# A change to a kernel

A Trainium2 kernel in raw Bass. Each change is traced through the code before it is run; then its result is given, and at the end why.

## The inputs

From the reference program:

~~~python
D_MODEL = 1024
BATCH = 1
SEQ = 256
DEPTH = 1
GRID_W = 64
CTX_LEN = 256
HEAD_DIM = 64
N_Q_HEADS = 8
N_KV_HEADS = 2
Q_GROUP = N_Q_HEADS // N_KV_HEADS
ATT_Q_W = N_Q_HEADS * HEAD_DIM
ATT_KV_W = N_KV_HEADS * HEAD_DIM
Q_BLOCK = 128
ROPE_THETA = 10000.0
ROPE_AXIS_DIM = HEAD_DIM // 2
HY_W = D_MODEL // 4
HY_ORDER = 2
HY_SHORT = 3
HY_BANDS = 16
HY_EMB = 2 * HY_BANDS + 1
HY_FFN = 64
HY_DECAY_TARGET = 1e-2
HY_DECAY_SHORT_PCT = 0.3
HY_DECAY_LONG_PCT = 1.5
FN_GROUPS = 4
FN_GROUP_W = D_MODEL // 16
FN_W = FN_GROUPS * FN_GROUP_W
MIX_W = ATT_Q_W + HY_W + FN_W
N_BRANCH = 3
OFF_Q = 0
OFF_K = OFF_Q + ATT_Q_W
OFF_V = OFF_K + ATT_KV_W
OFF_HY = OFF_V + ATT_KV_W
OFF_FN = OFF_HY + (HY_ORDER + 1) * HY_W
OFF_GATE = OFF_FN + FN_W
IN_W = OFF_GATE + N_BRANCH * D_MODEL
N_EXPERTS = 16
EXPERT_FF = 2 * D_MODEL
CAPACITY_FACTOR = 2
EPS = 1e-6
DEPTH_2 = 2
PLE_DIM = 256
D_MIX = D_MODEL
MLA_HEADS = 8
MLA_NOPE = 64
MLA_ROPE = 32
MLA_V = 64
Q_LORA = 256
KV_LORA = 128
def setup_inputs(seed=0):
    out = dict(first_inputs(seed))
    for name, value in second_inputs(seed + 1).items():
        if name != "x":
            out[name + "_2"] = value
    return out
def setup_inputs(seed=0):
    import zlib
    import numpy as np
    out = dict(_drawn_inputs(seed))
    spreads = {}
    factors = {'norm1_g': 5.089,
     'norm2_g': 5.782,
     'q_gain': 8.0,
     'k_gain': 8.0,
     'hy_short_b': 6.568,
     'hy_f_b1': 5.246,
     'hy_f_b2': 4.217,
     'hy_f_freq': 8.0,
     'q_norm_2': 7.341,
     'kv_norm_2': 3.752,
     'group_out_norm_2': 3.273}
    for name, (base, spread) in spreads.items():
        noise = np.random.default_rng([zlib.crc32(name.encode()), seed]).standard_normal(out[name].shape)
        drawn = base * np.exp(spread * noise) if base else spread * noise
        out[name] = jnp.asarray(drawn.astype(out[name].dtype))
    for name, factor in factors.items():
        out[name] = (out[name] * factor).astype(out[name].dtype)
    return out
~~~

## The kernel

This version passes the check below. Parts that the changes do not touch are left out, as marked.

~~~python
import math
from contextlib import ExitStack
import numpy as np
import concourse.bass as bass
from concourse import mybir
EPS = 1e-6
TAU = 2.0 * math.pi
C1 = 6.28125
C2 = float(np.float32(round((TAU - C1) * 2.0**21) / 2.0**21))
C3 = float(np.float32(TAU - C1 - C2))
MAGIC = 12582912.0
SLOTS = 6
class Queue:
    def __init__(self, engine, sem, chained):
        self.engine, self.sem, self.chained, self.n, self.seen = engine, sem, chained, 0, {}
    def wait(self, *marks):
        for mark in marks:
# ... lines 18 to 20 left out
    def do(self, fn, *marks, mark=True):
        self.wait(*marks)
        if self.chained:
            self.wait((self.sem, self.n))
        instruction = fn(self.engine)
# ... lines 26 to 30 left out
def program(nc, D, out):
# ... lines 32 to 37 left out
    with ctx:
        scope = [ctx]
        def sb(name, shape, dt=f32):
            return scope[-1].enter_context(nc.sbuf_tensor(name, shape, dt))
# ... lines 42 to 44 left out
        dve = Queue(nc.vector, sem("s_dve"), True)
        act = Queue(nc.scalar, sem("s_act"), True)
        pool = Queue(nc.gpsimd, sem("s_pool"), True)
        s_out = sem("s_out")
        PS = ctx.enter_context(nc.psum_tensor("PS", [128, 8, 512], f32))
        ring = sb("ring", [128, SLOTS, 2048])
        XN = sb("XN", [128, 2, 1024])
        T1 = sb("T1", [128, 1024])
        T2 = sb("T2", [128, 1024])
        SS = sb("SS", [128, 2, 512])
        stat = sb("stat", [128, 96])
# ... lines 56 to 62 left out
        def const(name, t=None):
            d = D[name]
            if t is None:
                t = sb("c_" + name, list(d.shape), d.dtype)
            s = sem("l_" + name)
# ... lines 68 to 100 stand in the diff
            def __init__(self, src, shape):
                self.n = len(items)
                self.src = src
                self.free = None
# ... lines 105 to 107 left out
                self.dst = flat if len(shape) == 1 else flat.rearrange("p (a b) -> p a b", a=shape[0])
                self.ap = self.dst
                self.mark = (s_ring[slot], 16 * (self.n // SLOTS + 1))
                items.append(self)
        def item(name, i, shape=None):
            src = D[name][i]
            return Item(src, list(src.shape[1:]) if shape is None else shape)
        XT = sb("XT", [128, 8, 256])
# ... lines 116 to 126 stand in the diff
        AT = sb("AT", [128, 2, 512])
        def V(fn, *w):
            return dve.do(fn, *w)
        def A(fn, *w):
            return act.do(fn, *w)
        def G(fn, *w):
            return pool.do(fn, *w)
        def mm(o, l, r, start, stop, *w, mark=False, skip=False):
            return pe.do(lambda e: e.matmul(o, l, r, start=start, stop=stop, skip_group_check=skip),
                         *w, mark=mark)
        def tr(o, i, *w, mark=False):
            n = i.shape[0]
            return pe.do(lambda e: e.transpose(o, i, ident[0:n, 0:n]), *w, mark=mark)
        free = [[] for _ in range(8)]
        def take(b):
            pe.wait(*free[b])
            free[b] = []
        def copy(q, o, i, *w):
            if q is act:
                return A(lambda e: e.activation(o, i, ACT.Copy), *w)
            return V(lambda e: e.tensor_copy(o, i), *w)
# ... lines 148 to 156 left out
        def rstd(col, n, width, after, scale=1.0):
# ... lines 158 to 166 left out
        def normalise(src, *w, o=None):
            o = XN if o is None else o
            for m in range(2):
                a = A(lambda e, m=m: e.activation(T1[:, :], src[:, m, :], ACT.Square,
                                                  accum_out=stat[:, m:m + 1]), *w)
            r = rstd(0, 2, 1024, a)
            v = V(lambda e: e.tensor_scalar(o[:, 0, :], src[:, 0, :], stat[:, 0:1], None, ALU.mult), *w)
            a = A(lambda e: e.activation(o[:, 1, :], src[:, 1, :], ACT.Copy, scale=stat[:, 1:2]), r)
            return v, a
        def turned(src, dst, n, banks, marks, sc=None, sh=None, extra=()):
            done = []
            for k0 in range(0, n, 2):
                b = banks[(k0 // 2) % len(banks)]
                take(b)
                ks = range(k0, min(k0 + 2, n))
                for k in ks:
                    for m in range(2):
                        t = tr(PS[:, b, (k % 2) * 256 + m * 128:(k % 2) * 256 + m * 128 + 128],
                               src[:, m, k * 128:k * 128 + 128], l_id, *marks, mark=(k == ks[-1] and m == 1))
                for k in ks:
                    o, i = dst[:, k, :], PS[:, b, (k % 2) * 256:(k % 2) * 256 + 256]
                    q = (dve, act)[(k0 // 2) % 2]
                    if sc is None:
                        d = copy(q, o, i, t, *extra)
                    else:
                        d = affine(q, o, i, sc(k), None if sh is None else sh(k), t, *extra)
                    free[b].append(d)
                done.append(d)
# ... lines 195 to 260 stand in the diff
            take(b)
            for m in range(2):
                for k in range(8):
                    kv_last = mm(PS[:, b, m * 256:m * 256 + 256], src[:, k, m * 128:m * 128 + 128],
                                 it.ap[:, k, :], k == 0, k == 7, it.mark, *mk, mark=(k == 7))
        it.free = kv_last
        take(6)
        take(7)
        wq = [item("wq", 0), item("wq", 1)]
        for m in range(2):
            for k in range(8):
                w = wq[k // 4]
# ... lines 273 to 278 stand in the diff
                                                  src(m), ACT.Square), *w)
                a = V(lambda e, m=m: e.tensor_reduce(stat[:, col + m * nh:col + m * nh + nh],
                                                     T1[:, 0:nh * hd].rearrange("p (h d) -> p h d", h=nh), X, ALU.add), a)
                act.wait(a)
            r = rstd(col, 2 * nh, hd, a, scale)
            for m in range(2):
                V(lambda e, m=m: e.tensor_tensor(
                    o(m), src(m), stat[:, col + m * nh:col + m * nh + nh].unsqueeze(2).to_broadcast([128, nh, hd]),
                    ALU.mult), *w)
                r = V(lambda e, m=m: e.tensor_tensor(
                    o(m), o(m), gain.unsqueeze(1).to_broadcast([128, nh, hd]), ALU.mult), l_small)
            return r
        def rope(o, m, nh, cos2, sin2, first, second, tmp):
            c = cos2.unsqueeze(1)
            s = sin2.unsqueeze(1)
            hd = cos2.shape[-1]
            t = tmp[:, 0:nh * hd].rearrange("p (h d) -> p h d", h=nh)
            V(lambda e: e.tensor_tensor(first(t), second(o), first(s).to_broadcast([128, nh, hd // 2]), ALU.mult))
# ... lines 297 to 302 stand in the diff
        kv_ps = PS[:, 4:6, :].rearrange("p a (m c) -> p (a m) c", m=2)
        vv = VV[:, :, 0:128]
        d_v = V(lambda e: e.tensor_copy(vv, kv_ps[:, :, 128:256]), kv_last)
        k_ps = lambda t: kv_ps[:, t, 0:128].rearrange("p (h d) -> p h d", h=2)
        head_norm(lambda m: k_ps(m), lambda m: kn[:, m], 2, 64, 0, small[:, 64:128], 1.0, kv_last, d_v)
        d_k = head_norm(lambda m: k_ps(2 + m), lambda m: kn[:, 2 + m], 2, 64, 0, small[:, 64:128], 1.0, kv_last)
        dve.wait(l_ropeA)
        for m in range(2):
            d_k = rope(kn[:, m], m, 2, ropeA[:, m, 0, :], ropeA[:, m, 1, :], even, odd, T2)
# ... lines 312 to 314 left out
        d_q = head_norm(q_ps, lambda m: QK[:, m, :, 0:64], 8, 64, 0, small[:, 0:64], 0.125, q_last)
        free[6] += [d_q]
        free[7] += [d_q]
        for m in range(2):
            d_q = rope(QK[:, m, :, 0:64], m, 8, ropeA[:, m, 0, :], ropeA[:, m, 1, :], even, odd, T2)
        def heads_T(src, dst, nh, hd, mark_in, banks=(0, 1)):
            done = []
            for h2 in range(0, nh, 2):
                b = banks[(h2 // 2) % 2]
                take(b)
                for i in range(2):
                    for m in range(2):
                        t = tr(PS[0:hd, b, i * 256 + m * 128:i * 256 + m * 128 + 128], src(m, h2 + i),
                               l_id, mark_in, mark=(i == 1 and m == 1))
                d = copy((dve, act)[(h2 // 2) % 2], dst[0:hd, h2:h2 + 2, :].rearrange("p a b -> p (a b)"),
                         PS[0:hd, b, :], t)
# ... lines 331 to 336 stand in the diff
        take(1)
        for g in range(2):
            for t4 in range(4):
                t = tr(PS[0:64, g, t4 * 128:t4 * 128 + 128], kn[:, t4, g, :], l_id, d_k, mark=(t4 == 3))
            d = copy((dve, act)[g], kt1[:, g, :], PS[0:64, g, :], t)
            free[g].append(d)
# ... lines 343 to 349 stand in the diff
            st = [dict() for _ in range(n)]
            def scores(g):
                hs, m, w = groups[g]
                b = g % 2
                take(b)
                for i, h in enumerate(hs):
                    t = mm(PS[:, b, i * w:i * w + w], q_of(h, m), k_of(h, w), True, True,
                           *ready, mark=(i == len(hs) - 1))
                src = PS[:, b, :]
                nh = len(hs)
                mask = mask_of(m, w)
                if mask is not None:
                    src = SS[:, b, :]
# ... lines 363 to 378 left out
            def turn(g):
# ... lines 380 to 385 left out
                d = copy((dve, act)[b], PT[:, b, :], PS[:, 2 + b, :], t, st[g - 2].get("p") if g > 1 else None)
                free[2 + b].append(d)
                st[g]["c"] = d
            def values(g):
                hs, m, w = groups[g]
                b = g % 2
                for i, h in enumerate(hs):
                    for kt in range(w // 128):
                        t = mm(PS[:, 4 + m, h * 64:h * 64 + 64],
                               PT[:, b, i * w + kt * 128:i * w + kt * 128 + 128], v_of(h, kt),
                               kt == 0, kt == w // 128 - 1, st[g]["c"], mark=True)
                st[g]["p"] = t
# ... lines 398 to 403 stand in the diff
            last = st[n - 1]["p"]
            V(lambda e: e.reciprocal(den[:, :, :], den[:, :, :]), st[n - 1]["e"])
            for m in range(2):
                d = V(lambda e, m=m: e.tensor_tensor(
                    AT[:, m, :].rearrange("p (h d) -> p h d", h=8),
                    PS[:, 4 + m, :].rearrange("p (h d) -> p h d", h=8),
                    den[:, m, :].unsqueeze(2).to_broadcast([128, 8, 64]), ALU.mult), last)
                free[4 + m].append(d)
            return d
        d = attend([([h], m, 512) for h in range(8) for m in range(2)],
# ... lines 414 to 518 stand in the diff
                for k in range(2):
# ... lines 520 to 525 stand in the diff
            ya, yb = v3(PT[:, 0, :]), v3(PT[:, 1, :])
            t1, t2 = v3(SS[:, 0, :]), v3(SS[:, 1, :])
            V(lambda e: e.tensor_tensor(ya, zs[0], hs[0], ALU.mult), t)
            V(lambda e: e.tensor_tensor(t1, zs[1], hs[1], ALU.mult))
            da = V(lambda e: e.tensor_tensor(ya, ya, t1, ALU.subtract))
            V(lambda e: e.tensor_tensor(yb, zs[0], hs[1], ALU.mult))
            V(lambda e: e.tensor_tensor(t2, zs[1], hs[0], ALU.mult))
            db = V(lambda e: e.tensor_tensor(yb, yb, t2, ALU.add))
            free[0].append(db)
            free[1].append(db)
            take(2)
            for m in range(2):
                for i, y in enumerate((ya, yb)):
# ... lines 539 to 544 stand in the diff
                                                 ALU.add), t)
                d = V(lambda e, m=m: e.tensor_tensor(o(m), SS[:, 0, 0:256], gate(m), ALU.mult))
            free[2].append(d)
            return d
        z2 = T1[:, 0:512].rearrange("p (m c) -> p m c", m=2)
        d = long_conv(lambda m: U[:, m, 0:256], lambda m: z2[:, m, :], lambda m: U[:, m, 256:512], 0, *m_u, d_h)
        hyo = AT[:, :, 0:256]
# ... lines 552 to 567 stand in the diff
            take(b)
            for m in range(2):
                t = mm(PS[:, b, :], fx[:, m, c * 128:c * 128 + 128], dft[:, 2 + m, :, :].rearrange("p a b -> p (a b)"),
# ... lines 571 to 595 stand in the diff
            ms = []
            for j, (src, k0, nk) in enumerate(srcs):
                b = 4 + (3 * n + j) % 4
                take(b)
                for i in range(2):
                    for k in range(nk):
                        t = mm(PS[:, b, i * 256:i * 256 + 256], it.ap[:, k0 + k, i * 128:i * 128 + 128],
                               src[:, k, :], k == 0, k == nk - 1, it.mark, *m_att, *m_hy, d_fn, mark=True)
                ms.append((b, t))
            it.free = t
# ... lines 606 to 619 stand in the diff
                b = 4 + 2 * n + m
                take(b)
                for k in range(8):
# ... lines 623 to 636 stand in the diff
        sh2 = lambda k: modT[:, 24 + k, 0:1]
        m_xn = normalise(XR, d_x)
        m_xT = turned(XN, XT, 8, (0, 1, 2, 3), m_xn, sc2, sh2, (m_aff2,))
        take(4)
        for m in range(2):
            for k in range(8):
                t = mm(PS[:, 4, m * 16:m * 16 + 16], XT[:, k, m * 128:m * 128 + 128], wr[:, k, :], k == 0, k == 7,
                       *m_xT, l_wr, mark=(k == 7))
# ... lines 645 to 648 left out
        d = V(lambda e: e.tensor_tensor(aff[:, :, :], lg, r1[:, 0:2].unsqueeze(2).to_broadcast([128, 2, 16]),
                                        ALU.subtract))
# ... lines 651 to 716 left out
        for ex in range(16):
# ... lines 718 to 751 left out
            for c in range(4):
                its = [item("md", (ex * 4 + c) * 2 + p) for p in range(2)]
                for n in range(2):
                    for j in range(4):
                        t = mm(PS[32 * j:32 * j + 32, n, :], PT[:, 0, c * 128 + 32 * j:c * 128 + 32 * j + 32],
                               its[j // 2].ap[:, j % 2, n * 512:n * 512 + 512], c == 0, c == 3,
                               its[j // 2].mark, d, mark=(j == 3), skip=True)
                its[0].free = its[1].free = t
            y = [copy(dve, T1[:, 0:512], PS[:, 0, :], t, prev.get("scatter")),
                 copy(act, T1[:, 512:1024], PS[:, 1, :], t)]
            free[0].append(y[0])
            free[1].append(y[1])
            for m in range(2):
                for n in range(2):
                    t = mm(PS[:, 4 + 2 * m + n, :], PW[:, 0, m * 128:m * 128 + 128], T1[:, n * 512:n * 512 + 512],
                           ex == 0, ex == 15, *y, pw, mark=True, skip=True)
# ... lines 768 to 774 stand in the diff
        m_xn = normalise(XR, d_x, o=XR)
        row = item("rows", 0)
        for m in range(2):
            d_x = V(lambda e, m=m: e.tensor_tensor(XR[:, m, :], XR[:, m, :], row.ap, ALU.mult), row.mark, *m_xn)
        row.free = d_x
        scope.pop().close()
# ... lines 781 to 841 left out
        def add_normed(b0, gain_row, scale, last):
# ... lines 843 to 846 left out
            row = item("rows", gain_row)
# ... lines 848 to 855 left out
        def ffn(lf, gcol, gain_row):
# ... lines 857 to 865 left out
            hm, dn, ready = {}, {}, {}
# ... lines 867 to 914 left out
        def wide_rows(name, l, rd):
            for b in (4, 5, 6, 7):
                take(b)
            for j in range(4):
                c, kh = j // 2, j % 2
# ... lines 920 to 939 left out
        for l in range(2):
# ... lines 941 to 944 left out
            XT2 = sb(f"XT2_{l}", [128, 8, 256])
            KT = XT2
            QT = sb(f"QT_{l}", [128, 8, 256])
            mix = sb(f"mix_{l}", [128, 8, 256])
            VV = sb(f"VV_{l}", [128, 4, 512])
            AT = sb(f"AT_{l}", [128, 2, 512])
            PP = sb(f"PP_{l}", [128, 4, 512])
            PB, PT = PP[:, 0:2, :], PP[:, 2:4, :]
            QK = sb(f"QK_{l}", [128, 2, 8, 96])
# ... lines 954 to 977 left out
            DQ = mix[:, 0:4, :].rearrange("p a b -> p (a b)").rearrange("p (m h d) -> p m h d", m=2, h=8)
            DK = mix[:, 4:8, :].rearrange("p a b -> p (a b)").rearrange("p (m h d) -> p m h d", m=2, h=8)
# ... lines 980 to 1006 left out
            m_qt = heads_T(lambda m, h: QK[:, m, h, :], QT, 8, 96, d_mq, (0, 1))
            it = item("wkvu", l)
            KK = PP[:, :, :].rearrange("p a b -> p (a b)")[:, 0:1536].rearrange("p (m h d) -> p m h d", m=2, h=8)
            for m in range(2):
                for c in range(2):
# ... lines 1012 to 1015 left out
                    src = PS[:, b, :].rearrange("p (h d) -> p h d", h=4)
# ... lines 1017 to 1023 left out
            m_kt = heads_T(lambda m, h: KK[:, m, h, :], KT, 8, 96, d_kk, (2, 3))
            groups = [([0, 1, 2, 3], 0, 128), ([4, 5, 6, 7], 0, 128)] + [([h, h + 1], 1, 256) for h in (0, 2, 4, 6)]
# ... lines 1026 to 1039 left out
            m_qt = heads_T(lambda m, h: DQ[:, m, h, :], QT, 8, 64, d_dqk, (0, 1))
            m_kt = heads_T(lambda m, h: DK[:, m, h, :], KT, 8, 64, d_dqk, (2, 3))
# ... lines 1042 to 1074 left out
            row = item("rows", 4 + 4 * l)
            for m in range(2):
                V(lambda e, m=m: e.scalar_tensor_tensor(T2[:, :], XN[:, m, :], stat[:, m:m + 1], row.ap,
                                                        ALU.mult, ALU.mult), row.mark)
                d_x = V(lambda e, m=m: e.tensor_tensor(XR[:, m, :], XR[:, m, :], T2[:, :], ALU.add))
            row.free = d_x
        sync = Queue(nc.sync, None, False)
        for it in items:
# ... lines 1083 to 1087 left out
            nc.sync.dma_start(it.dst, it.src).then_inc(it.mark[0], 16)
        sync.wait(d_x)
        nc.sync.dma_start(out[0].rearrange("(m p) d -> p m d", p=128), XR[:, :, :]).then_inc(s_out, 16)
        sync.wait((s_out, 16))
def constants():
# ... lines 1093 to 1095 left out
    sel2 = np.zeros((128, 2), f)
    selb = np.zeros((128, 128), f)
# ... lines 1098 to 1102 left out
    row = np.repeat(np.arange(n // 64), 64).astype(np.float64)
# ... lines 1104 to 1111 left out
    pos = np.arange(n, dtype=np.float64)
# ... lines 1113 to 1132 left out
    cd = np.zeros((128, 3, 128))
    for g in range(2):
        s = slice(64 * g, 64 * g + 64)
        cd[s, 0, s] = np.cos(tc) / 128.0
        cd[s, 1, s] = -np.sin(tc) / 128.0
# ... lines 1138 to 1150 left out
def blocks(w, kg, nb):
    K, N = w.shape
    a = w.reshape(K // 128 // kg, kg, 128, N // nb, nb)
    return np.ascontiguousarray(a.transpose(3, 0, 2, 1, 4).reshape(-1, 128, kg, nb))
def cols(v):
    v = v.reshape(-1, 128)
    return np.ascontiguousarray(v.T)
def layout(I):
    d = dict(constants())
    c2 = np.zeros((128, 8, 32), np.float32)
    c2[:, :, 0] = I["c"][0].reshape(8, 128).T
    c2[:, :, 1] = I["c_ctx"].reshape(8, 128).T
    d["c2T"] = c2
    tok = lambda a: np.ascontiguousarray(a.reshape(2, 128, -1).transpose(1, 0, 2))
    d["ctx_t"], d["x_t"] = tok(I["ctx"][0]), tok(I["x"][0])
    d["wmod"] = blocks(I["w_mod"][0], 4, 512)
# ... lines 1167 to 1173 stand in the diff
    w = I["w_in"][0]
    d["wkv"] = blocks(w[:, 512:768], 8, 256)
    d["wq"] = blocks(w[:, 0:512], 4, 512)
    d["why"] = blocks(w[:, 768:1536], 8, 256)
    d["wfn"] = blocks(w[:, 1536:1792], 8, 256)
    d["wgt"] = blocks(w[:, 1792:4864], 8, 256)
    d["wbr"] = blocks(I["w_branch"][0], 8, 256)
    d["wout"] = blocks(I["w_out"][0], 4, 512)
    d["fw1"] = np.ascontiguousarray(I["hy_f_w1"][0])
    d["fw2"] = np.concatenate([I["hy_f_w2"][0], I["hy_f_w3"][0]], axis=1)
    d["fvec"] = np.stack([I["hy_f_b1"][0], I["hy_f_b2"][0], I["hy_f_freq"][0]], axis=1)
    sw = np.concatenate([I["hy_short_w"][0], I["hy_short_b"]], axis=0)
    d["swT"] = np.ascontiguousarray(sw.reshape(4, 6, 128).transpose(2, 1, 0))
# ... lines 1187 to 1217 left out
def kernel(**inputs):
# ... lines 1219 to 1223 left out
    D = {k: nc.dram_tensor(f"in_{k}", a.shape, _mybir.dt.from_np(a.dtype), kind="ExternalInput").ap()
# ... lines 1225 to 1229 left out
~~~

## The check

Each version is built for the chip and then run in the instruction-level simulator with its race detector on. The run must end, and the outputs must be finite and agree with the reference within bounds. A version can fail by a data race, a semaphore race, a deadlock, NaN or inf, wrong values, a read of memory that it has not written, or a refusal by the build. The simulator fills memory that was never written with NaN and refuses most reads of bytes that still belong to an earlier tile.

## Change 1, to the kernel above

~~~diff
--- before.py
+++ after.py
@@ -68,33 +68,39 @@
             nc.scalar.dma_start(t[tuple(slice(None) for _ in d.shape)], d).then_inc(s, 16)
             return t, (s, 16)
         ident, l_id = const("ident")
-        small, l_small = const("small")
-        posi, l_pos = const("pos")
-        invs, l_inv = const("invs")
-        gT, l_gT = const("gT")
-        XR, l_x = const("x_t")
+        small = sb("c_small", [128, 128])
+        posi = sb("c_pos", [128, 2], mybir.dt.int32)
+        invs = sb("c_invs", [128, 48])
+        gT = sb("c_gT", [128, 86])
+        XR = sb("XR", [128, 2, 1024])
         first = ctx.enter_context(ExitStack())
         scope.append(first)
+        feats, l_feats = const("feats")
+        fw1, l_fw1 = const("fw1")
+        fvec, l_fvec = const("fvec")
+        fw2, l_fw2 = const("fw2")
         c2T, l_c2T = const("c2T")
+        sel2, l_sel2 = const("sel2")
+        bmodT, l_bm = const("bmodT")
+        decay, l_decay = const("decay")
+        cd, l_cd = const("cd")
+        dft, l_dft = const("dft")
         mix = sb("mix", [128, 8, 256])
         ctx_t, l_ctx = const("ctx_t", mix[:, :, :].rearrange("p (m a) b -> p m (a b)", m=2))
-        sel2, l_sel2 = const("sel2")
+        l_x = const("x_t", XR)[1]
         selb, l_selb = const("selb")
-        bmodT, l_bm = const("bmodT")
         n1T, l_n1 = const("n1T")
         ropeA, l_ropeA = const("ropeA")
-        feats, l_feats = const("feats")
-        fw1, l_fw1 = const("fw1")
-        fw2, l_fw2 = const("fw2")
-        fvec, l_fvec = const("fvec")
-        decay, l_decay = const("decay")
         swT, l_sw = const("swT")
-        dft, l_dft = const("dft")
         dftT, l_dftT = const("dftT")
-        cd, l_cd = const("cd")
         hyb, l_hyb = const("hyb")
         wr, l_wr = const("wr")
         iota, l_iota = const("iota")
+        small, l_small = const("small", small)
+        posi, l_pos = const("pos", posi)
+        invs, l_inv = const("invs", invs)
+        gT, l_gT = const("gT", gT)
+        HRI = sb("HRI", [128, 2, 2, 512])
         s_ring = [sem(f"s_ring{i}") for i in range(SLOTS)]
         items = []
         class Item:
@@ -116,11 +122,11 @@
         XT2 = sb("XT2", [128, 8, 256])
         modT = sb("modT", [128, 48, 2])
         affA = sb("affA", [128, 8, 4])
-        gB = sb("gB", [128, 1024])
+        gB = sb("gB", [128, 2, 1024])
         big = sb("big", [128, 24 * 256])
         PB = sb("PB", [128, 2, 512])
         PT = sb("PT", [128, 2, 512])
-        QK = big[:, 1536:3072].rearrange("p (m h d) -> p m h d", m=2, h=8)
+        QK = mix[:, 0:6, :].rearrange("p a b -> p (a b)").rearrange("p (m h d) -> p m h d", m=2, h=8)
         QT = sb("QT", [128, 8, 256])
         KT = XT2
         VV = sb("VV", [128, 4, 128])
@@ -195,66 +201,125 @@
             return done[-2:]
         c2s = sb("c2s", [128, 8, 32])
         m_c2 = A(lambda e: e.activation(c2s[:, :, :], c2T[:, :, :], ACT.Silu), l_c2T)
-        ev = PT
         ev_free = [None, None]
         ev_n = 0
-        def mod_rows(n, b):
+        queue = []
+        def fill(n):
+            while n > 0 and queue:
+                if next(queue[0], None) is None:
+                    queue.pop(0)
+                else:
+                    n -= 1
+        def drain():
+            while queue:
+                fill(1)
+        d_mod = {}
+        def mod_work(n, ev, gate=None):
+            nonlocal ev_n
+            b, tb = 6, 7
             take(b)
             for kh in range(2):
                 it = item("wmod", 2 * n + kh)
                 for j in range(4):
-                    last = mm(PS[32 * j:32 * j + 32, b, :], c2s[:, kh * 4 + j, :], it.ap[:, j, :],
-                              kh == 0, kh == 1, m_c2, it.mark, mark=(j == 3), skip=True)
-                it.free = last
-            return last
-        def mod_ev(n, b):
-            nonlocal ev_n
-            last = mod_rows(n, b)
+                    t = mm(PS[32 * j:32 * j + 32, b, :], c2s[:, kh * 4 + j, :], it.ap[:, j, :],
+                           kh == 0, kh == 1, m_c2, it.mark, mark=(j == 3), skip=True)
+                it.free = t
+            yield 1
             i = ev_n % 2
             ev_n += 1
-            d = copy((dve, act)[i], ev[:, i, :], PS[:, b, :], last, ev_free[i])
+            d = copy((dve, act)[i], ev[:, i, :], PS[:, b, :], t, ev_free[i])
             free[b].append(d)
-            return i, d
-        def mod_cols(n, b, tb):
-            i, d = mod_ev(n, b)
+            yield 1
             take(tb)
-            for q in range(4):
-                t = mm(PS[:, tb, 2 * q:2 * q + 2], ev[:, i, q * 128:q * 128 + 128], sel2[:, :],
-                       True, True, d, l_sel2, mark=(q == 3))
+            if gate is None:
+                for q in range(4):
+                    t = mm(PS[:, tb, 2 * q:2 * q + 2], ev[:, i, q * 128:q * 128 + 128], sel2[:, :],
+                           True, True, d, l_sel2, mark=(q == 3))
+                rows = bmodT[:, 4 * n:4 * n + 4].unsqueeze(2).to_broadcast([128, 4, 2])
+                o, x, w = modT[:, 4 * n:4 * n + 4, :], PS[:, tb, 0:8].rearrange("p (a b) -> p a b", b=2), l_bm
+            else:
+                t = mm(PS[:, tb, :], selb[:, :], ev[:, i, :], True, True, d, l_selb, mark=True)
+                bias = item("bmodg", gate * 2 + n % 2)
+                rows, w = bias.ap, bias.mark
+                o, x = gB[:, gate, (n % 2) * 512:(n % 2) * 512 + 512], PS[:, tb, :]
             ev_free[i] = t
-            o = modT[:, 4 * n:4 * n + 4, :]
-            bb = bmodT[:, 4 * n:4 * n + 4].unsqueeze(2).to_broadcast([128, 4, 2])
-            d = V(lambda e: e.tensor_tensor(o, PS[:, tb, 0:8].rearrange("p (a b) -> p a b", b=2), bb, ALU.add),
-                  t, l_bm)
-            free[tb].append(d)
-            return d
-        def mod_bcast(n, b, tb, which):
-            half = n % 2
-            i, d = mod_ev(n, b)
-            take(tb)
-            t = mm(PS[:, tb, :], selb[:, :], ev[:, i, :], True, True, d, l_selb, mark=True)
-            ev_free[i] = t
-            rows = None
-            if half == 0:
-                rows = item("bmodg", which)
-                mod_bcast.rows = rows
-            rows = mod_bcast.rows
-            o = gB[:, half * 512:half * 512 + 512]
-            d = V(lambda e: e.tensor_tensor(o, PS[:, tb, :], rows.ap[:, half * 512:half * 512 + 512], ALU.add),
-                  t, rows.mark)
-            if half == 1:
-                rows.free = d
-            free[tb].append(d)
-            return d
+            yield 1
+            d_mod[n] = V(lambda e: e.tensor_tensor(o, x, rows, ALU.add), t, w)
+            if gate is not None:
+                bias.free = d_mod[n]
+            free[tb].append(d_mod[n])
+        m_ctx = normalise(ctx_t, l_ctx, o=ctx_t)
+        m_xn = normalise(XR, l_x)
         for n in range(4):
-            m_mod = mod_cols(n, n % 2, 2 + n % 2)
-        V(lambda e: e.tensor_scalar(affA[:, :, 0:2], modT[:, 8:16, :], 1.0, None, ALU.add), m_mod)
+            queue.append(mod_work(n, AT))
+        def sine(o, tmp, rows, cols, *w):
+            a, k = o[0:rows, 0:cols], tmp[0:rows, 0:cols]
+            V(lambda e: e.tensor_scalar(k, a, 1.0 / TAU, MAGIC, ALU.mult, ALU.add), *w)
+            V(lambda e: e.tensor_scalar(k, k, -MAGIC, None, ALU.add))
+            for c in (C1, C2, C3):
+                V(lambda e, c=c: e.scalar_tensor_tensor(a, k, -c, a, ALU.mult, ALU.add))
+            return V(lambda e: e.tensor_scalar(a, a, 3.1415925, -3.1415925, ALU.min, ALU.max))
+        take(4)
+        t = mm(PS[0:64, 4, 0:256], fw1[:, :], feats[:, :], True, True, l_fw1, l_feats, mark=True)
+        V(lambda e: e.tensor_scalar(T1[0:64, 0:256], PS[0:64, 4, 0:256], fvec[:, 0:1], fvec[:, 2:3],
+                                    ALU.add, ALU.mult), t, l_fvec)
+        d = sine(T1, T2, 64, 256)
+        fill(2)
+        a = A(lambda e: e.activation(T1[0:64, 0:256], T1[0:64, 0:256], ACT.Sin), d)
+        t = mm(PS[0:64, 4, 256:512], fw2[:, 0:64], T1[0:64, 0:256], True, True, a, l_fw2, mark=True)
+        V(lambda e: e.tensor_scalar(T1[0:64, 0:256], PS[0:64, 4, 256:512], fvec[:, 1:2], fvec[:, 2:3],
+                                    ALU.add, ALU.mult), t)
+        d = sine(T1, T2, 64, 256)
+        free[4].append(d)
+        fill(2)
+        a = A(lambda e: e.activation(T1[0:64, 0:256], T1[0:64, 0:256], ACT.Sin), d)
+        FF = XT2[:, :, :].rearrange("p a b -> p (a b)").rearrange("p (m s c) -> p m s c", m=2, s=2)
+        for m in range(2):
+            for s in range(2):
+                fill(1)
+                b = 2 * m + s
+                take(b)
+                t = mm(PS[:, b, :], T1[0:64, m * 128:m * 128 + 128], fw2[:, 64 + s * 512:64 + s * 512 + 512],
+                       True, True, a, mark=True)
+                d = V(lambda e, m=m, s=s, b=b: e.tensor_tensor(
+                    FF[:, m, s, :].rearrange("p (o c) -> p o c", o=2),
+                    PS[:, b, :].rearrange("p (o c) -> p o c", o=2),
+                    decay[:, m, s, :].unsqueeze(1).to_broadcast([128, 2, 256]), ALU.mult), t, l_decay)
+                free[b].append(d)
+        take(5)
+        t_abs = [None, None]
+        for m in range(2):
+            for s in range(2):
+                i = (2 * m + s) % 2
+                a = A(lambda e, m=m, s=s, i=i: e.activation(PB[:, i, :], FF[:, m, s, :], ACT.Abs), d, t_abs[i])
+                t = mm(PS[:, 5, :], cd[:, 2, :], PB[:, i, :], m == 0 and s == 0, m == 1 and s == 1,
+                       a, l_cd, mark=True)
+                t_abs[i] = t
+        fill(1)
+        rn = T2[:, 0:512]
+        d_rn = V(lambda e: e.reciprocal(rn, PS[:, 5, :]), t)
+        free[5].append(d_rn)
+        for m in range(2):
+            V(lambda e, m=m: e.tensor_tensor(PT[:, m, :], FF[:, m, 0, :], FF[:, m, 1, :], ALU.add))
+            d = V(lambda e, m=m: e.tensor_tensor(SS[:, m, :], FF[:, m, 0, :], FF[:, m, 1, :], ALU.subtract))
+        HR = HRI[:, 0, :, :]
+        HI = HRI[:, 1, :, :]
+        for i, (src, dst) in enumerate(((PT, HR), (SS, HI))):
+            for k in range(2):
+                b = 2 * i + k
+                take(b)
+                for m in range(2):
+                    t = mm(PS[:, b, :], dft[:, i, m, k * 128:k * 128 + 128], src[:, m, :], m == 0, m == 1,
+                           d, l_dft, mark=True)
+                fill(1)
+                d_h = V(lambda e, k=k, b=b, dst=dst: e.tensor_tensor(dst[:, k, :], PS[:, b, :], rn, ALU.mult), t)
+                free[b].append(d_h)
+        drain()
+        V(lambda e: e.tensor_scalar(affA[:, :, 0:2], modT[:, 8:16, :], 1.0, None, ALU.add), d_mod[3])
         m_affA = V(lambda e: e.tensor_tensor(affA[:, :, 0:2], affA[:, :, 0:2],
                                              n1T[:, 0:8].unsqueeze(2).to_broadcast([128, 8, 2]), ALU.mult), l_n1)
-        marks = normalise(ctx_t, l_ctx)
-        m_cT = turned(XN, XT2, 8, (0, 1), marks, lambda k: affA[:, k, 1:2], lambda k: modT[:, k, 1:2], (m_affA,))
-        marks = normalise(XR, l_x, *m_cT)
-        m_xT = turned(XN, XT, 8, (2, 3), marks, lambda k: affA[:, k, 0:1], lambda k: modT[:, k, 0:1], (m_affA,))
+        m_cT = turned(ctx_t, XT2, 8, (0, 1, 2, 3), m_ctx, lambda k: affA[:, k, 1:2], lambda k: modT[:, k, 1:2], (m_affA,))
+        m_xT = turned(XN, XT, 8, (0, 1, 2, 3), m_xn, lambda k: affA[:, k, 0:1], lambda k: modT[:, k, 0:1], (m_affA,))
         it = item("wkv", 0)
         for half, src, mk in ((0, XT, m_xT), (1, XT2, m_cT)):
             b = 4 + half
@@ -273,6 +338,76 @@
                 q_last = mm(PS[:, 6 + m, :], XT[:, k, m * 128:m * 128 + 128], w.ap[:, k % 4, :],
                             k == 0, k == 7, w.mark, *m_xT, mark=(k == 7))
         wq[0].free = wq[1].free = q_last
+        d_gate = []
+        def gate_work(n):
+            it = item("wgt", n)
+            b = 6 + n % 2
+            take(b)
+            for i in range(2):
+                for k in range(8):
+                    t = mm(PS[:, b, i * 256:i * 256 + 256], it.ap[:, k, i * 128:i * 128 + 128], XT[:, k, :],
+                           k == 0, k == 7, it.mark, *m_xT, mark=(k == 7))
+                    if k == 3 or (k == 7 and i == 0):
+                        yield 1
+            it.free = t
+            yield 1
+            d = copy((dve, act)[n % 2], big[:, n * 512:n * 512 + 512], PS[:, b, :], t)
+            free[b].append(d)
+            d_gate.append(d)
+        HP = XN[:, 0, 0:516].rearrange("p (a b) -> p a b", a=2)
+        HS = XN[:, 1, :].rearrange("p (i a b) -> p i a b", i=2, a=2)
+        U = mix[:, 0:6, :].rearrange("p a b -> p (a b)").rearrange("p (m c) -> p m c", m=2)
+        fx = mix[:, 6:8, :]
+        m_u = []
+        t_u = [None, None]
+        def hy_work(n):
+            it = item("why", n)
+            b = 6 + n % 2
+            take(b)
+            for i in range(2):
+                for k in range(8):
+                    t = mm(PS[:, b, i * 256:i * 256 + 256], it.ap[:, k, i * 128:i * 128 + 128], XT[:, k, :],
+                           k == 0, k == 7, it.mark, mark=(k == 7))
+                    if k == 3 or (k == 7 and i == 0):
+                        yield 1
+            it.free = t
+            yield 1
+            d = copy(dve, HP[:, :, 1:257], PS[:, b, :].rearrange("p (a b) -> p a b", a=2), t, g0)
+            free[b].append(d)
+            for i in range(2):
+                c = 2 * n + i
+                o = HS[:, n % 2, i, :]
+                V(lambda e: e.tensor_scalar(o, HP[:, i, 0:256], swT[:, c, 0:1], swT[:, c, 3:4], ALU.mult, ALU.add),
+                  l_sw, t_u[n % 2])
+                for j in (1, 2):
+                    d = V(lambda e: e.scalar_tensor_tensor(o, HP[:, i, j:j + 256], swT[:, c, j:j + 1], o,
+                                                           ALU.mult, ALU.add))
+            yield 1
+            take(b)
+            for i in range(2):
+                for m in range(2):
+                    t = tr(PS[:, b, m * 256 + i * 128:m * 256 + i * 128 + 128], HS[:, n % 2, i, m * 128:m * 128 + 128],
+                           d, mark=(i == 1 and m == 1))
+            t_u[n % 2] = t
+            yield 1
+            d = copy(act, U[:, :, n * 256:n * 256 + 256], PS[:, b, :].rearrange("p (m c) -> p m c", m=2), t)
+            free[b].append(d)
+            m_u.append(d)
+        d_fx = []
+        def fn_work():
+            it = item("wfn", 0)
+            take(7)
+            for m in range(2):
+                for k in range(8):
+                    t = mm(PS[:, 7, m * 256:m * 256 + 256], XT[:, k, m * 128:m * 128 + 128], it.ap[:, k, :],
+                           k == 0, k == 7, it.mark, mark=(k == 7))
+                    if k == 3 or (k == 7 and m == 0):
+                        yield 1
+            it.free = t
+            yield 1
+            d = copy(act, fx, PS[:, 7, :].rearrange("p (a b) -> p a b", a=2), t)
+            free[7].append(d)
+            d_fx.append(d)
         def head_norm(src, o, nh, hd, col, gain, scale, *w):
             for m in range(2):
                 a = A(lambda e, m=m: e.activation(T1[:, 0:nh * hd].rearrange("p (h d) -> p h d", h=nh),
@@ -297,6 +432,8 @@
             V(lambda e: e.tensor_tensor(second(t), first(o), second(s).to_broadcast([128, nh, hd // 2]), ALU.mult))
             V(lambda e: e.tensor_tensor(o, o, c.to_broadcast([128, nh, hd]), ALU.mult))
             return V(lambda e: e.tensor_tensor(o, o, t, ALU.add))
+        for n in range(2):
+            queue.append(gate_work(n))
         even = lambda a: a[:, :, 0::2]
         odd = lambda a: a[:, :, 1::2]
         kn = SS[:, 0, :].rearrange("p (t h d) -> p t h d", t=4, h=2)
@@ -331,6 +468,7 @@
                 free[b].append(d)
                 done.append(d)
             return done[-2:]
+        drain()
         marks = []
         kt1 = KT[0:64, 0:4, :].rearrange("p (g a) b -> p g (a b)", g=2)
         take(0)
@@ -343,7 +481,18 @@
             marks.append(d)
         m_kt = marks
         m_qt = heads_T(lambda m, h: QK[:, m, h, 0:64], QT, 8, 64, d_q, (2, 3))
-        def attend(groups, q_of, k_of, v_of, mask_of, ready):
+        g0 = G(lambda e: e.memset(HP[:, :, 0:1], 0.0), *m_xT)
+        g0 = G(lambda e: e.memset(HP[:, :, 257:258], 0.0))
+        queue.append(hy_work(0))
+        queue.append(hy_work(1))
+        queue.append(hy_work(2))
+        queue.append(fn_work())
+        ev2 = XT2[:, 4:8, :].rearrange("p (i a) b -> p i (a b)", i=2)
+        for n in range(2, 12):
+            queue.append(gate_work(n))
+            if n < 10:
+                queue.append(mod_work(n + 2, ev2, {4: 0, 5: 0, 10: 1, 11: 1}.get(n + 2)))
+        def attend(groups, q_of, k_of, v_of, mask_of, ready, steps=0):
             take(4)
             take(5)
             n = len(groups)
@@ -398,6 +547,7 @@
             for g in range(n + 1):
                 if g < n:
                     scores(g)
+                fill(steps)
                 if g:
                     turn(g - 1)
                     values(g - 1)
@@ -414,105 +564,9 @@
                    lambda h, m: QT[0:64, h, m * 128:m * 128 + 128],
                    lambda h, w: kt1[:, h // 4, :],
                    lambda h, kt: VV[:, kt, (h // 4) * 64:(h // 4) * 64 + 64],
-                   lambda m, w: None, m_kt + m_qt + [d_v])
+                   lambda m, w: None, m_kt + m_qt + [d_v], 2)
         attT = QT[:, 0:4, :]
         m_att = turned(AT, attT, 4, (0, 1), [d])
-        HP = big[:, 0:6 * 258].rearrange("p (a b) -> p a b", a=6)
-        HS = big[:, 6 * 258:6 * 258 + 6 * 256].rearrange("p (a b) -> p a b", a=6)
-        U = mix[:, 0:6, :].rearrange("p a b -> p (a b)").rearrange("p (m c) -> p m c", m=2)
-        g0 = G(lambda e: e.memset(HP[:, :, 0:1], 0.0), d)
-        g0 = G(lambda e: e.memset(HP[:, :, 257:258], 0.0))
-        for n in range(3):
-            it = item("why", n)
-            b = 2 + n % 2
-            take(b)
-            for i in range(2):
-                for k in range(8):
-                    t = mm(PS[:, b, i * 256:i * 256 + 256], it.ap[:, k, i * 128:i * 128 + 128], XT[:, k, :],
-                           k == 0, k == 7, it.mark, mark=(k == 7))
-            it.free = t
-            d = copy((dve, act)[n % 2], HP[:, 2 * n:2 * n + 2, 1:257],
-                     PS[:, b, :].rearrange("p (a b) -> p a b", a=2), t)
-            free[b].append(d)
-            for i in range(2):
-                c = 2 * n + i
-                V(lambda e, c=c: e.tensor_scalar(HS[:, c, :], HP[:, c, 0:256], swT[:, c, 0:1], swT[:, c, 3:4],
-                                                 ALU.mult, ALU.add), d, g0, l_sw)
-                for j in (1, 2):
-                    d_hs = V(lambda e, c=c, j=j: e.scalar_tensor_tensor(
-                        HS[:, c, :], HP[:, c, j:j + 256], swT[:, c, j:j + 1], HS[:, c, :], ALU.mult, ALU.add))
-        for c in range(6):
-            b = 6 + (c // 2) % 2
-            if c % 2 == 0:
-                take(b)
-            for m in range(2):
-                t = tr(PS[:, b, m * 256 + (c % 2) * 128:m * 256 + (c % 2) * 128 + 128],
-                       HS[:, c, m * 128:m * 128 + 128], d_hs, mark=True)
-            if c % 2:
-                d_u = copy((dve, act)[(c // 2) % 2], U[:, :, (c - 1) * 128:(c + 1) * 128],
-                           PS[:, b, :].rearrange("p (m c) -> p m c", m=2), t)
-                free[b].append(d_u)
-                if c == 1:
-                    m_u = [d_u]
-                else:
-                    m_u.append(d_u)
-        def sine(o, tmp, rows, cols, *w):
-            a, k = o[0:rows, 0:cols], tmp[0:rows, 0:cols]
-            V(lambda e: e.tensor_scalar(k, a, 1.0 / TAU, MAGIC, ALU.mult, ALU.add), *w)
-            V(lambda e: e.tensor_scalar(k, k, -MAGIC, None, ALU.add))
-            for c in (C1, C2, C3):
-                V(lambda e, c=c: e.scalar_tensor_tensor(a, k, -c, a, ALU.mult, ALU.add))
-            return V(lambda e: e.tensor_scalar(a, a, 3.1415925, -3.1415925, ALU.min, ALU.max))
-        take(4)
-        t = mm(PS[0:64, 4, 0:256], fw1[:, :], feats[:, :], True, True, l_fw1, l_feats, mark=True)
-        V(lambda e: e.tensor_scalar(T1[0:64, 0:256], PS[0:64, 4, 0:256], fvec[:, 0:1], fvec[:, 2:3],
-                                    ALU.add, ALU.mult), t, l_fvec)
-        d = sine(T1, T2, 64, 256)
-        a = A(lambda e: e.activation(T1[0:64, 0:256], T1[0:64, 0:256], ACT.Sin), d)
-        t = mm(PS[0:64, 4, 256:512], fw2[:, 0:64], T1[0:64, 0:256], True, True, a, l_fw2, mark=True)
-        V(lambda e: e.tensor_scalar(T1[0:64, 0:256], PS[0:64, 4, 256:512], fvec[:, 1:2], fvec[:, 2:3],
-                                    ALU.add, ALU.mult), t)
-        d = sine(T1, T2, 64, 256)
-        free[4].append(d)
-        a = A(lambda e: e.activation(T1[0:64, 0:256], T1[0:64, 0:256], ACT.Sin), d)
-        FF = XT2[:, :, :].rearrange("p a b -> p (a b)").rearrange("p (m s c) -> p m s c", m=2, s=2)
-        for m in range(2):
-            for s in range(2):
-                b = 2 * m + s
-                take(b)
-                t = mm(PS[:, b, :], T1[0:64, m * 128:m * 128 + 128], fw2[:, 64 + s * 512:64 + s * 512 + 512],
-                       True, True, a, mark=True)
-                d = V(lambda e, m=m, s=s, b=b: e.tensor_tensor(
-                    FF[:, m, s, :].rearrange("p (o c) -> p o c", o=2),
-                    PS[:, b, :].rearrange("p (o c) -> p o c", o=2),
-                    decay[:, m, s, :].unsqueeze(1).to_broadcast([128, 2, 256]), ALU.mult), t, l_decay)
-                free[b].append(d)
-        take(5)
-        t_abs = [None, None]
-        for m in range(2):
-            for s in range(2):
-                i = (2 * m + s) % 2
-                a = A(lambda e, m=m, s=s, i=i: e.activation(PB[:, i, :], FF[:, m, s, :], ACT.Abs), d, t_abs[i])
-                t = mm(PS[:, 5, :], cd[:, 2, :], PB[:, i, :], m == 0 and s == 0, m == 1 and s == 1,
-                       a, l_cd, mark=True)
-                t_abs[i] = t
-        rn = T2[:, 0:512]
-        d_rn = V(lambda e: e.reciprocal(rn, PS[:, 5, :]), t)
-        free[5].append(d_rn)
-        for m in range(2):
-            V(lambda e, m=m: e.tensor_tensor(PT[:, m, :], FF[:, m, 0, :], FF[:, m, 1, :], ALU.add))
-            d = V(lambda e, m=m: e.tensor_tensor(SS[:, m, :], FF[:, m, 0, :], FF[:, m, 1, :], ALU.subtract))
-        HR = XN[:, 0, :].rearrange("p (k c) -> p k c", k=2)
-        HI = XN[:, 1, :].rearrange("p (k c) -> p k c", k=2)
-        for i, (src, dst) in enumerate(((PT, HR), (SS, HI))):
-            for k in range(2):
-                b = 2 * i + k
-                take(b)
-                for m in range(2):
-                    t = mm(PS[:, b, :], dft[:, i, m, k * 128:k * 128 + 128], src[:, m, :], m == 0, m == 1,
-                           d, l_dft, mark=True)
-                d_h = V(lambda e, k=k, b=b, dst=dst: e.tensor_tensor(dst[:, k, :], PS[:, b, :], rn, ALU.mult), t)
-                free[b].append(d_h)
         def long_conv(z, o, gate, order, *w):
             for i in range(2):
                 take(i)
@@ -520,6 +574,7 @@
                     for m in range(2):
                         t = mm(PS[:, i, k * 256:k * 256 + 256], dft[:, i, m, k * 128:k * 128 + 128], z(m),
                                m == 0, m == 1, *w, mark=True)
+            fill(4)
             zs = [PS[:, i, :].rearrange("p (k c) -> p k c", k=2) for i in range(2)]
             hs = [h[:, :, order * 256:order * 256 + 256] for h in (HR, HI)]
             v3 = lambda a: a.rearrange("p (k c) -> p k c", k=2)
@@ -539,6 +594,7 @@
                     for k in range(2):
                         t = mm(PS[:, 2, m * 256:m * 256 + 256], dftT[:, i, k, m * 128:m * 128 + 128], y[:, k, :],
                                i == 0 and k == 0, i == 1 and k == 1, db, l_dftT, mark=True)
+            fill(2)
             for m in range(2):
                 V(lambda e, m=m: e.tensor_tensor(SS[:, 0, 0:256], z(m), hyb[:, order, :], ALU.mult), l_hyb)
                 V(lambda e, m=m: e.tensor_tensor(SS[:, 0, 0:256], SS[:, 0, 0:256], PS[:, 2, m * 256:m * 256 + 256],
@@ -552,16 +608,7 @@
         d = long_conv(lambda m: z2[:, m, :], lambda m: hyo[:, m, :], lambda m: U[:, m, 512:768], 1, d)
         hyT = QT[:, 4:6, :]
         m_hy = turned(hyo, hyT, 2, (0, 1), [d])
-        it = item("wfn", 0)
-        take(3)
-        for m in range(2):
-            for k in range(8):
-                t = mm(PS[:, 3, m * 256:m * 256 + 256], XT[:, k, m * 128:m * 128 + 128], it.ap[:, k, :],
-                       k == 0, k == 7, it.mark, mark=(k == 7))
-        it.free = t
-        fx = PB[:, 0, :].rearrange("p (m c) -> p m c", m=2)
-        d = copy(act, PB[:, 0, :], PS[:, 3, :], t)
-        free[3].append(d)
+        d = d_fx[0]
         f1 = PT
         for c in range(2):
             b = 4 + c
@@ -571,25 +618,15 @@
                        m == 0, m == 1, d, mark=True)
             dd = copy((dve, act)[c], f1[:, c, :], PS[:, b, :], t)
             free[b].append(dd)
-            take(6)
+            if c == 0:
+                take(3)
             for i in range(2):
-                t = mm(PS[:, 6, c * 256:c * 256 + 256], cd[:, i, :], f1[:, c, i * 256:i * 256 + 256],
+                t = mm(PS[:, 3, c * 256:c * 256 + 256], cd[:, i, :], f1[:, c, i * 256:i * 256 + 256],
                        i == 0, i == 1, dd, mark=True)
         fnT = QT[:, 6:8, :]
-        d_fn = V(lambda e: e.tensor_copy(fnT.rearrange("p a b -> p (a b)"), PS[:, 6, :]), t)
-        free[6].append(d_fn)
-        GT = big[:, :].rearrange("p (a b) -> p a b", a=24)
-        for n in range(12):
-            it = item("wgt", n)
-            b = n % 4
-            take(b)
-            for i in range(2):
-                for k in range(8):
-                    t = mm(PS[:, b, i * 256:i * 256 + 256], it.ap[:, k, i * 128:i * 128 + 128], XT[:, k, :],
-                           k == 0, k == 7, it.mark, mark=(k == 7))
-            it.free = t
-            d_g = A(lambda e, n=n, b=b: e.activation(big[:, n * 512:n * 512 + 512], PS[:, b, :], ACT.Sigmoid), t)
-            free[b].append(d_g)
+        d_fn = V(lambda e: e.tensor_copy(fnT.rearrange("p a b -> p (a b)"), PS[:, 3, :]), t)
+        free[3].append(d_fn)
+        drain()
         for n in range(4):
             it = item("wbr", n)
             srcs = ((attT, 0, 4), (hyT, 4, 2), (fnT, 6, 2))
@@ -606,14 +643,13 @@
             o = mix[:, 2 * n:2 * n + 2, :].rearrange("p a b -> p (a b)")
             g = lambda j: big[:, (8 * j + 2 * n) * 256:(8 * j + 2 * n) * 256 + 512]
             for j, (b, t) in enumerate(ms):
+                d_g = A(lambda e: e.activation(g(j), g(j), ACT.Sigmoid), d_gate[4 * j + n])
                 dst = o if j == 0 else T1[:, 0:512]
                 d = V(lambda e, j=j, b=b, dst=dst: e.tensor_tensor(dst, PS[:, b, :], g(j), ALU.mult), t, d_g)
                 free[b].append(d)
                 if j:
                     d = V(lambda e: e.tensor_tensor(o, o, T1[:, 0:512], ALU.add))
         m_mix = d
-        for n in (4, 5):
-            mod_bcast(n, n % 2, 2 + n % 2, 0)
         for n in range(2):
             w2 = [item("wout", 2 * n), item("wout", 2 * n + 1)]
             for m in range(2):
@@ -623,14 +659,10 @@
                     t = mm(PS[:, b, :], mix[:, k, m * 128:m * 128 + 128], w2[k // 4].ap[:, k % 4, :],
                            k == 0, k == 7, w2[k // 4].mark, m_mix, mark=(k == 7))
                 c = slice(n * 512, n * 512 + 512)
-                V(lambda e, b=b, c=c: e.tensor_tensor(T1[:, 0:512], PS[:, b, :], gB[:, c], ALU.mult), t)
+                V(lambda e, b=b, c=c: e.tensor_tensor(T1[:, 0:512], PS[:, b, :], gB[:, 0, c], ALU.mult), t)
                 d_x = V(lambda e, m=m, c=c: e.tensor_tensor(XR[:, m, c], XR[:, m, c], T1[:, 0:512], ALU.add))
                 free[b].append(d_x)
             w2[0].free = w2[1].free = t
-        for n in (6, 7, 8, 9):
-            m_mod = mod_cols(n, n % 2, 2 + n % 2)
-        for n in (10, 11):
-            mod_bcast(n, n % 2, 2 + n % 2, 1)
         V(lambda e: e.tensor_scalar(affA[:, :, 2:3], modT[:, 32:40, 0:1], 1.0, None, ALU.add))
         m_aff2 = V(lambda e: e.tensor_tensor(affA[:, :, 2:3], affA[:, :, 2:3], n1T[:, 8:16].unsqueeze(2), ALU.mult))
         sc2 = lambda k: affA[:, k, 2:3]
@@ -768,7 +800,7 @@
             prev["scatter"] = t
         for m in range(2):
             src = PS[:, 4 + 2 * m:6 + 2 * m, :].rearrange("p a b -> p (a b)")
-            V(lambda e, src=src: e.tensor_tensor(T2[:, :], src, gB[:, :], ALU.mult), t)
+            V(lambda e, src=src: e.tensor_tensor(T2[:, :], src, gB[:, 1, :], ALU.mult), t)
             d_x = V(lambda e, m=m: e.tensor_tensor(XR[:, m, :], XR[:, m, :], T2[:, :], ALU.add))
             free[4 + 2 * m].append(d_x)
             free[5 + 2 * m].append(d_x)
@@ -1167,7 +1199,7 @@
     d["bmodT"] = cols(I["b_mod"][0])
     row = lambda a: np.ascontiguousarray(np.broadcast_to(a[:, None, :], (a.shape[0], 128, a.shape[1])))
     bm = I["b_mod"][0].reshape(6, 1024)
-    d["bmodg"] = row(np.stack([bm[2], bm[5]]))
+    d["bmodg"] = row(bm[[2, 5]].reshape(4, 512))
     d["n1T"] = np.concatenate([cols(I["norm1_g"][0]), cols(I["norm2_g"][0])], axis=1)
     d["small"] = np.ascontiguousarray(np.broadcast_to(
         np.concatenate([I["q_gain"][0], I["k_gain"][0]])[None, :], (128, 128)))
~~~

### Trace

**Step 1. Inventory in diff order.**
- Constants: `small`, `posi`, `invs`, `gT` and `XR` get explicit tensors, and their loads are reordered on the scalar DMA queue. `HRI` [128,2,2,512] is new.
- `gB` grows to [128,2,1024]. `QK` moves from `big` to `mix[:, 0:6]`.
- Modulation becomes the generator `mod_work` (banks 6, 7; ev in `AT` for n=0 to 3, then `ev2`), driven by `queue`, `fill` and `drain`.
- The norms of `ctx_t` (in place) and `XR` move ahead of everything. The Hyena filter moves up (banks 0-5, T1, T2, PB, PT, SS, XT2, HRI).
- New generators: `gate_work` (big), `hy_work` (HP, HS in XN; U in mix) and `fn_work` (fx in `mix[:, 6:8]`).
- `attend` gets `steps`, and `long_conv` gets fills. The old hy, filter, fn and gate blocks go.
- Sigmoid moves into the branch merge. The late mod calls go, `gB` gets an index, and `bmodg` becomes four rows of 512.

**Step 2. Constant loads.** `small = sb("c_small", [128, 128])` is later filled by `const("small", small)`. `XR` is filled by `l_x = const("x_t", XR)[1]`, and its first reader is `normalise(XR, l_x)`, which waits on that mark. `ident` is still loaded before any transpose, and `tr` gets a mark for it through `l_id` in `turned`. These accesses have their loads behind them.

**Step 3. The two norms.** The printed helper, called first with `ctx_t`, gives this sequence:
- ACT: Square m=0 writes `T1` and `stat[:, 0:1]`; Square m=1 writes `T1` and `stat[:, 1:2]`.
- `r = rstd(0, 2, 1024, a)` leaves its result in `stat[:, 0:2]`.
- DVE: `v = V(... tensor_scalar(o[:, 0, :], src[:, 0, :], stat[:, 0:1] ...), *w)`, which reads `stat[:, 0:1]`.
- ACT: `activation(o[:, 1, :], ..., scale=stat[:, 1:2])`, which waits on `r`.

The next call is `normalise(XR, l_x)`. Its first instruction is ACT Square m=0 with `accum_out=stat[:, 0:1]`, and its waits are `*w`, here only `l_x`, plus ACT's chain on `s_act`.

Does anything order that write after the DVE read of `stat[:, 0:1]` in `v`? ACT has seen `r`, but `v` is a different DVE instruction, and the copy waits on `r`, not `v`. The chain covers only ACT's own earlier work. `l_x` is a load issued from the scalar queue at the start and says nothing of DVE. The mark of `v` is in `m_ctx`, first used by `turned(ctx_t, ...)` much later.

The removed code had `normalise(XR, l_x, *m_cT)`. `m_cT` comes from transposes that waited on both norm marks, so it closed this pair. That wait is gone and nothing printed replaces it.

**Step 4. Test against the omitted lines.** The body of `rstd` is left out. Whatever it does happens before `r`, or at least before `v` is issued on DVE, since `v` is added after the call returns. The second `rstd` comes after the second Squares. So neither hidden body can order `v` before the second Square m=0. The omitted lines of `Queue.wait` and `do` handle marks passed in, and no mark of `v` is passed to ACT. In time, DVE would probably finish its 1024 elements during ACT's copy, but that is luck: the Trainium skill says the engines run in parallel and synchronise only through semaphores. The two accesses touch the same four bytes per partition, one of them a write.

**Step 5. Other bytes of the same pair.** `stat[:, 1:2]` is read by the ACT copy and rewritten by ACT, and the chain orders those. `T1` is only ACT's until the filter's DVE write, which comes after the second `rstd` waited for the Squares. `ctx_t` in place: the Squares read before `r`, and the writes follow. Only column 0 stays open.

**Step 6. Modulation and filter.** n=0: bank 6 gets the matmuls, ev slot 0 is written, bank 7 gets four columns, and DVE adds into `modT`. n=1 takes slot 1, and n=2 waits on `ev_free[0]`. For n=3, `drain()` runs before `d_mod[3]` is read. The filter uses banks 0-5, away from 6 and 7. `FF` in XT2 is read by Abs, whose result PE consumes before the context transposes overwrite XT2. Those transposes' marks order both readers.

**Step 7. Aliases.** `QK` over `mix`: its first writer waits on `q_last`, after the `ctx_t` transposes in PE order, and the Trainium skill has matmuls completing in program order. `U` over `QK`: the copy waits on transposes issued after `heads_T` read QK. `HP` in XN: the memset waits on `m_xT`. HP column data is rewritten by DVE, which also reads it. `ev2` is `XT2[:, 4:8]` beside `kt1` in `[:, 0:4]`, so they are disjoint.

**Step 8. Banks and queue.** In attention, scores use banks 0 and 1, turns 2 and 3, and values 4 and 5. Fills use 6 and 7, each through `take`. Only `queue[0]` advances, so ring items are consumed in creation order, with `free` set before the sixth-later item is generated. No wait cycle shows. `long_conv` fills avoid banks 0-2.

**Step 9. Gates.** `g(j)` starts at (8j+2n)·256 = (4j+n)·512, which matches `d_gate[4*j+n]`. Sigmoid is in place, and DVE waits on `d_g`. The `bmodg` pieces index gate·2 + n%2: 4→0, 5→1, 10→2, 11→3, matching the reshape of rows 2 and 5. The SBUF total cannot be formed from the printed lines.

**Step 10. Weighing.** The values and shapes look right. The open item is Step 3: ACT's accumulator write to `stat[:, 0:1]` for XR against DVE's scalar read of it for the context, unordered on every schedule because no semaphore joins them. It comes very early, ahead of anything else suspected. The forecast is a data race report.

Verdict before the run: it fails with a data race (chance of passing: 7 in 100).

### Result

The version failed with a data race.

~~~text
RaceCondition: Single-core race (core 0)
WRITE(stat) without proper synchronization with prior op READ(stat) which is DVE instruction #5, but this WRITE is only synchronized with DVE instructions through #4.
Prior Instruction I-97 : DVE TensorScalarPtr wait:S[s_dve]>=4 out=[dt.float32@mix_set:[[2048, 128], [1, 1024]]] in=[dt.float32@mix_set:[[2048, 128], [1, 1024]], dt.float32@stat_set:[[96, 128], [1, 1]]] op0=AluOpType.mult reverse0=False op1=AluOpType.bypass reverse1=False apply_transpose=False is_tensor_scalar_addr=False is_scalar_tensor_tensor=False is_tensor_tensor_scan=False negate_second_output=False  update:S[s_dve]++1
Current Instruction I-103 : ACT Activation wait:S[s_act]>=4 out=[dt.float32@T1_set:[[1024, 128], [1, 1024]], dt.float32@stat_set:[[96, 128], [1, 1]]] in=[dt.float32@XR_set:[[2048, 128], [1, 1024]], 0, 1, 0] func=ActivationFunctionType.Square  update:S[s_act]++1
~~~

## Trying a fix

Step 3 already found it: READ(stat) I-97 is DVE instruction #5, the context `tensor_scalar`; WRITE(stat) I-103 is the XR Square m=0, synchronised with DVE only through #4. The repair must pass that reader's mark, `m_ctx[0]`, to the second norm; the later printed `normalise` calls wait for `d_x`.

~~~diff
--- before.py
+++ after.py
@@ -250,5 +250,5 @@
             free[tb].append(d_mod[n])
         m_ctx = normalise(ctx_t, l_ctx, o=ctx_t)
-        m_xn = normalise(XR, l_x)
+        m_xn = normalise(XR, l_x, m_ctx[0])
         for n in range(4):
             queue.append(mod_work(n, AT))
~~~

`m_ctx[0]` is the mark of the DVE read, so both XR Squares now wait for it before they write `stat`. It was produced by an instruction issued earlier that waits for nothing of the second norm, so no wait cycle arises, and no tensor grows. The early norms, the banks 6 and 7 fills and the aliases over `mix`, `XN` and `XT2` look ordered. The remaining risk is a second fault behind this early one, likely in left-out lines. Chance of passing: 86 in 100.

The patched version passed the check.

The pass confirms that the mark of the context's DVE read, handed to the second norm, closes the race, and that no second fault showed in the simulator; the patched version was not run on a chip. The patch cures the fault. It gives up only the overlap of the XR Squares with that DVE scaling; both norms still run ahead of the filter. The printed code shows no other place to mend.

## Why change 1 failed

The rule comes from the Trainium skill's architecture page: engines run in parallel, and only a semaphore orders them.

The kernel before the change had `marks = normalise(XR, l_x, *m_cT)`. `m_cT` came from the `affine` instructions on DVE and ACT, which waited on transposes that had waited on both norm marks.

The missing order is real on a chip too: an early write would scale the context by the wrong statistic. DVE and the ACT copy both start from `r`, so the read probably comes first; whether a chip would ever lose is not run.

The trace in hindsight. Step 3 decided it, and Step 4 rightly showed that the left-out body of `rstd` cannot order `v` before the second call's Square.

Two details of Step 6 are false. It says "bank 7 gets four columns". Four matmuls each write two columns, `PS[:, tb, 2 * q:2 * q + 2]`, so eight are filled, as `PS[:, tb, 0:8]` reads. It also says that the context transposes overwrite XT2. The transposes write PSUM, and the DVE and ACT instructions that `turned` issues after them write XT2. Those wait on the transposes' marks, so the order it claims still stands.

Step 8's claim on ring items rests partly on left-out lines of `Item` and of the final loop. The patched version's pass settles the doubts on aliases, banks, the queue and the SBUF total of Step 9 for the checker only. The trace named no second fault, and none showed.

To carry over. When a helper that reuses a small scratch such as `stat` is called again with fewer wait marks, check that the second call's first write to it on one engine is ordered, directly or through other marks, after the last read of the same bytes by the first call on the other engine, not just after the intermediate result `r`.
